# A change to a kernel

A Trainium2 kernel in raw Bass. Each change is traced through the code before it is run; then its result is given, and at the end why.

## The inputs

From the reference program:

~~~python
D_MODEL = 1024
BATCH = 1
SEQ = 256
DEPTH = 2
HEAD_DIM = 64
NSA_HEADS = 4
DIFF_HEADS = 4
FOX_HEADS = 8
NSA_WIDTH = NSA_HEADS * HEAD_DIM
DIFF_WIDTH = DIFF_HEADS * HEAD_DIM
FOX_WIDTH = FOX_HEADS * HEAD_DIM
MIX_WIDTH = NSA_WIDTH + DIFF_WIDTH + FOX_WIDTH
NSA_KV_HEADS = 1
NSA_GROUP = NSA_HEADS // NSA_KV_HEADS
NSA_BRANCHES = 3
CMP_BLOCK = 32
CMP_STRIDE = 16
CMP_HIDDEN = 256
SLC_BLOCK = 64
SLC_TOPK = 16
WINDOW = 512
DIFF_QK_DIM = HEAD_DIM // 2
DIFF_V_DIM = HEAD_DIM
D_FF = 2752
PLE_DIM = 256
ROPE_THETA = 10000.0
QUERY_BLOCK = 128
SLC_QUERY_BLOCK = 32
LN_EPS = 1e-5
NEG_BIG = -1e30
DEEPNORM_ALPHA = (2.0 * DEPTH) ** 0.25
DEEPNORM_BETA = (8.0 * DEPTH) ** -0.25
IN_SPLITS = (
    NSA_WIDTH,
    6 * NSA_KV_HEADS * HEAD_DIM,
    NSA_BRANCHES * NSA_HEADS,
    2 * DIFF_HEADS * DIFF_QK_DIM,
    2 * DIFF_HEADS * DIFF_QK_DIM,
    DIFF_HEADS * DIFF_V_DIM,
    FOX_WIDTH, FOX_WIDTH, FOX_WIDTH,
    FOX_HEADS,
)
IN_COLS = sum(IN_SPLITS)
N_MOD = 9
def setup_inputs(seed=0):
    out = dict(first_inputs(seed))
    for name, value in second_inputs(seed + 1).items():
        if name != "x":
            out[name + "_2"] = value
    return out
def setup_inputs(seed=0):
    import zlib
    import numpy as np
    out = dict(_drawn_inputs(seed))
    spreads = {}
    factors = {'fox_b_f': 51.448,
     'nsa_pos_k': 200.0,
     'nsa_pos_v': 200.0,
     'nsa_phi_k1': 28.798,
     'nsa_phi_k2': 28.361,
     'diff_lambda': 5.678,
     'diff_subln_g': 176.418,
     'ple_b_gate': 22.853,
     'conv_pw1_b_2': 8.0,
     'conv_dw_b_2': 6.09,
     'conv_ln_g_2': 3.005,
     'conv_ln_b_2': 8.0,
     'conv_pw2_b_2': 5.129,
     'attn_sink_2': 8.0,
     'nsa_phi_v1': 3.256,
     'nsa_phi_v2': 2.95}
    for name, (base, spread) in spreads.items():
        noise = np.random.default_rng([zlib.crc32(name.encode()), seed]).standard_normal(out[name].shape)
        drawn = base * np.exp(spread * noise) if base else spread * noise
        out[name] = __import__('jax').numpy.asarray(drawn.astype(out[name].dtype))
    for name, factor in factors.items():
        out[name] = (out[name] * factor).astype(out[name].dtype)
    return out
~~~

## The kernel

This version passes the check below. Parts that the changes do not touch are left out, as marked.

~~~python
import math
from contextlib import ExitStack
import numpy as np
import concourse.bass as bass
from concourse import mybir
P = 128
D = 1024
KT = D // P
S = 256
ST = S // P
DEPTH = 2
FF = 2816
# ... lines 13 to 21 left out
CMP_BLOCK, CMP_STRIDE = 32, 16
NC = (S - CMP_BLOCK) // CMP_STRIDE + 1
HID = 256
# ... lines 25 to 31 stand in the diff
F32 = mybir.dt.float32
F32R = mybir.dt.float32r
ALU = mybir.AluOpType
# ... lines 35 to 37 left out
PROJ_SCALE = [1.0, 1.0, 64 ** -0.5, 32 ** -0.5, 1.0, 64 ** -0.5, 64 ** -0.5, 1.0, 1.0]
V_SLC, V_WIN, V_DIFF, V_FOX, V_ALL = 0, 64, 128, 384, 896
def columns():
# ... lines 41 to 47 stand in the diff
                   (f"fox_b{l}", 1), (f"lam{l}", 4 * 32), (f"subln{l}", 64),
                   (f"ada_b{l}", NMOD * KT), (f"norm_g{l}", 3 * KT)]
    at, place = 0, {}
# ... lines 51 to 54 left out
def lay_constants(inp):
    place, width = columns()
    c = np.zeros((P, width), np.float32)
    def put(name, a, rows=slice(0, P)):
        s, w = place[name]
        c[rows, s:s + w] = a
# ... lines 61 to 81 left out
    inv = (np.float32(10000.0) ** (-np.arange(16, dtype=np.float32) / np.float32(16))).astype(np.float32)
    t = np.arange(S)
    where = np.where((p % 64 < 32)[:, None], (t // 64)[None, :], (t % 64)[None, :]).astype(np.float32)
    ang = where * inv[p % 16][:, None]
    put("ax_cos", np.cos(ang))
    put("ax_sin", np.sin(ang) * np.where(p % 32 < 16, -1.0, 1.0)[:, None])
    seen = (ends[None, None, :] <= np.arange(S).reshape(ST, P).T[:, :, None])
    put("cmp_add", np.where(seen, 0.0, NEG).reshape(P, ST * NC))
# ... lines 90 to 96 stand in the diff
    put("final_g", cols(inp["final_g_2"]))
    put("sink", np.broadcast_to(inp["attn_sink_2"].reshape(1, 16), (P, 16)))
    put("conv_w", inp["conv_dw_w_2"][0].reshape(TAPS, KT, P).transpose(2, 1, 0).reshape(P, KT * TAPS))
    put("conv_b", cols(inp["conv_dw_b_2"][0]))
    put("conv_ln_g", cols(inp["conv_ln_g_2"][0]))
    put("conv_ln_b", cols(inp["conv_ln_b_2"][0]))
    put("pw1_b", cols(inp["conv_pw1_b_2"][0]))
    put("pw2_b", cols(inp["conv_pw2_b_2"][0]))
    for l in range(DEPTH):
        put(f"ln_g{l}", cols(inp["ln_g"][l]))
        put(f"ln_b{l}", cols(inp["ln_b"][l]))
        put(f"ple_b{l}", cols(inp["ple_b_gate"][l]))
# ... lines 109 to 118 left out
def stream():
# ... lines 120 to 230 left out
    at = 0
# ... lines 232 to 244 left out
        elif kind in ("down", "rows"):
# ... lines 246 to 278 left out
class Seen:
    def __init__(self):
        self.at = {}
    def __call__(self, sem, n=1):
        self.at[sem.name] = self.at.get(sem.name, 0) + n
        return self.at[sem.name]
    def now(self, sem):
        return self.at.get(sem.name, 0)
def build(nc, weights, consts, norms, x_in, tokens_in, ctx_in, out, n_quarters):
# ... lines 288 to 290 left out
    with ExitStack() as stack:
        def sb(name, shape, dt=F32):
            return stack.enter_context(nc.sbuf_tensor(name, shape, dt))
        def sem(name):
            return stack.enter_context(nc.semaphore(name))
        ps = stack.enter_context(nc.psum_tensor("ps", [P, 8, 512], F32))
# ... lines 297 to 307 left out
        std = sb("std", [P, 512])
# ... lines 309 to 311 left out
        mod_a = sb("mod_a", [P, 3, KT, 2])
# ... lines 313 to 332 left out
        sums = sb("sums", [P, 32, 2])
# ... lines 334 to 336 left out
        rms = sb("rms", [P, 8])
        moments = sb("moments", [P, ST, 2, 6])
# ... lines 339 to 345 stand in the diff
            return flat[:, start:start + n].rearrange(f"p ({names}) -> p {names}", **dict(zip("abcd", shape)))
        def carve(start, *shape):
# ... lines 348 to 352 left out
        heads = carve(8960, ST, D)
# ... lines 354 to 360 left out
        square = hidden
        wide = hidden[:, KT:2 * KT, :]
        conv_in = carve(0, KT, 2, S + 2 * PAD)
        conv_out = carve(KT * 2 * (S + 2 * PAD), KT, 512)
# ... lines 365 to 369 left out
        def c(name, rows=slice(0, P)):
            s, w = place[name]
            return cst[rows, s:s + w]
# ... lines 373 to 397 left out
        stat_ready = sem("stat_ready")
        y_ready = sem("y_ready")
# ... lines 400 to 405 stand in the diff
        in_ready = sem("in_ready")
        sig_ready = sem("sig_ready")
# ... lines 408 to 499 left out
        def fills_before(l, n):
            return GROUPS * l + 6 * n + (4 if (n, l) != (2, 1) else 6)
        def has_fill(n, l):
            return (n, l) != (2, 1)
# ... lines 504 to 512 left out
            at = S + k % 2 * P
            return x[:, 4 * t + k // 2, at:at + P]
        def turned_x(k):
            return ps[:, 4 + k // 2, k % 2 * S:k % 2 * S + S]
        def y_bank(b):
            return ps[:, 4 + b, :].rearrange("p (t s) -> p t s", t=2)
        def halves(T):
            return [slice(i, i + S) for i in range(0, T, S)]
        def pieces(T):
            return [(k, h, cols) for k in range(KT) for h, cols in enumerate(halves(T))]
        ROPED = (T_KSLC, T_NQ, T_DQ, T_DK)
        FOXES = (T_FQ, T_FQ + 2, T_FK, T_FK + 2)
# ... lines 525 to 589 left out
        class PE:
# ... lines 591 to 609 left out
            def mm(self, out, lhsT, rhs, first, last, **kw):
                return nc.tensor.matmul(out, lhsT, rhs, start=first, stop=last, **kw)
# ... lines 612 to 701 left out
            def rows_product(self, n, lhs, ready):
                def product(t, a, f, w, first, last):
                    rows = slice(t * P, t * P + P)
# ... lines 705 to 714 left out
                ready(n - 1)
# ... lines 716 to 723 left out
                            m.then_inc(y_ready, 1)
            def stat(self, T, bank, ready, src, k):
                self.pe.wait_ge(ready, self.seen(ready))
# ... lines 727 to 741 stand in the diff
                if self.turns:
                    self.pe.wait_ge(cols_taken, self.turns)
                self.turns += 1
                self.pe.wait_ge(rows_taken, self.turns)
                for i in range(4):
                    m = self.mm(ps[:, bank, 2 * i:2 * i + 2], row_buf[:, i * P:i * P + P], c("row_sel"), True, True)
# ... lines 748 to 753 stand in the diff
                    w = self.raw_quarter()
                    strip = slice(32 * (k % 4), 32 * (k % 4) + 32)
                    self.done(self.mm(ps[strip, rows, :], cs[:, k, :], w, k < 4, k >= 4))
                self.fills += 1
            def stream(self, n, bank=5):
                self.pe.wait_ge(masks_ready, 3)
                for _ in range(n):
                    self.mm(ps[:, bank, :], r(ident_r[:]), r(low_r[:].unsqueeze(1).broadcast_to([P, 4, P])), True, True, skip_group_check=True)
            def fills_out(self):
                if self.fills:
                    self.pe.wait_ge(rows_taken, self.fills)
                if self.turns:
                    self.pe.wait_ge(cols_taken, self.turns)
            def post_norm(self, scale, eps, g, b):
# ... lines 768 to 771 left out
                self.fill(2, 3)
# ... lines 773 to 781 left out
                    if k % 2 == 1:
                        m.then_inc(x_turned, 1)
# ... lines 784 to 796 stand in the diff
                self.group([(ps[:, d, 0:S], True) for d in range(4)], S, coming=coming)
                w = [self.raw_quarter() for _ in range(4)]
                p = self.raw_quarter()
                for k in range(2):
                    for a in range(2):
                        for i in range(4):
                            d = 4 * a + i
                            m = self.mm(y_tile(S, d), w[2 * k + a][:, i * P:i * P + P], p[:, k * S:k * S + S], k == 0 and d % 2 == 0, k == 1,
                                        skip_group_check=True)
                        m.then_inc(quarter_done, 2 if k and a else 1)
                for d in range(4, KT):
                    self.pe.wait_ge(sig_ready, self.seen.now(sig_ready) + d - 3)
# ... lines 809 to 813 left out
            def mixer(self, l):
# ... lines 815 to 834 left out
                def swap(t, name, bank):
                    self.mm(ps[:, bank, :], c(name), proj[:, t:t + 2, :], True, True).then_inc(swapped, 1)
                def phi(part):
                    for n in range(4 * part, 4 * part + 4):
                        w = self.raw_quarter()
                        for i in range(2):
                            at = 32 * (2 * (n % 2) + i)
                            m = self.mm(ps[at:at + 32, 6, 0:HID], block_kv[:, 2 * n + i, :], w[:, i * HID:i * HID + HID], n < 2, n >= CMP_BLOCK // 2 - 2,
                                        skip_group_check=True)
# ... lines 844 to 867 left out
                self.mm(ps[0:32, 6, HID:2 * HID], c("sel32"), phi_s, True, True).then_inc(phi_summed, 1)
# ... lines 869 to 923 left out
                def scores(first):
# ... lines 925 to 931 left out
                    for m in range(2):
                        for n, (a, b) in enumerate(((high_at, high_at), (low_at, high_at), (high_at, low_at))):
                            for j in pair:
                                qt, kt, p0, wd, _, _ = JOBS[j][1][m]
                                rows = slice(p0, p0 + wd)
                                self.mm(ps[:, score_bank(j), m * S:m * S + kw], r(a(qt)[rows, 0, own]), r(b(kt)[rows, 0, 0:kw]),
                                        m == 0 and n == 0, False, skip_group_check=True)
                    for j in pair:
                        for m in range(2):
                            p0, wd, _, fh = JOBS[j][1][m][2:]
                            rows = slice(p0, p0 + wd)
                            if fh is not None:
                                self.mm(ps[:, score_bank(j), m * S:m * S + kw], r(pick_r[rows, fh:fh + 1].broadcast_to([64, P])), r(forget_r[rows, 0:kw]),
                                        False, False, skip_group_check=True)
                    for j in pair:
                        both = ps[:, score_bank(j), :].rearrange("p (m k) -> p m k", m=2)[:, :, t * P:kw]
                        self.mm(both, r(ident_r[:]), r(low_r[:].unsqueeze(1).broadcast_to([P, 2, P])), False, True,
                                skip_group_check=True).then_inc(score_ready, 1)
# ... lines 950 to 953 left out
                pe.wait_ge(out_taken, seen.now(out_taken))
# ... lines 955 to 1010 left out
            def conv(self):
                pe, seen = self.pe, self.seen
                coming = self.coming_input(512)
                for n in range(KT):
                    if n >= 2:
                        pe.wait_ge(conv_taken, seen.now(conv_taken) + n - 1)
                    for a in range(2):
                        self.group([(ps[:, 2 * (n % 2) + g, :], True) for g in range(2)], 512, coming=coming if n == 0 else None, halves=(a,))
                        self.fill(6, 7)
                seen(conv_taken, KT)
                self.fill(6, 7)
                self.fill(6, 7)
# ... lines 1023 to 1030 stand in the diff
                for d in range(2, KT):
                    self.tile(y_tile(512, d), 512)
                    self.follow(512, d)
            def attention(self):
                pe, seen = self.pe, self.seen
                i0 = seen.now(in_ready)
                seen(in_ready, 2 * KT)
                self.group([(ps[:, 0, 0:S], True), (ps[:, 0, S:512], False)], S, coming=[i0 + 2 * k + 1 for k in range(KT)])
                pe.wait_ge(in_ready, seen.now(in_ready))
# ... lines 1040 to 1043 left out
                for a in range(4):
                    h, lo = self.quarter()
                    for t in range(4):
                        for i in range(2):
                            k = 2 * a + i
                            m = self.mm3(ps[:, 6 + t // 2, 256 * (t % 2):256 * (t % 2) + 256], self.z(k, slice(t * P, t * P + P)),
                                         (h[:, i * 256:i * 256 + 256], lo[:, i * 256:i * 256 + 256]), k == 0 and t % 2 == 0, k == KT - 1,
                                         skip_group_check=True)
                    self.done(m)
                pe.wait_ge(proj_ready, seen(proj_ready, 6))
                for n in range(4):
                    self.mm(ps[:, n, :], c("swapax"), q_at[:, 2 * n:2 * n + 2, :], True, True).then_inc(swapped, 1)
                self.mm(ps[:, 4, :], c("swapax"), k_at[:, :, 0:S], True, True).then_inc(swapped, 1)
# ... lines 1057 to 1062 left out
                def scores(first):
                    pair = (first, first + 1)
                    for n, (a, b) in enumerate(((zh, zh), (zl, zh), (zh, zl))):
                        for j in pair:
                            t, p, g, i = JOBS2[j]
                            rows = slice(64 * i, 64 * i + 64)
                            at = S * (4 * p + g) + t * P
                            self.mm(ps[:, score_bank(j), :], r(flat(a)[rows, at:at + P]), r(flat(b)[rows, 2048 + 512 * p:2048 + 512 * p + 512]),
                                    n == 0, False, skip_group_check=True)
                    for j in pair:
                        t = JOBS2[j][0]
                        self.mm(ps[:, score_bank(j), P:2 * P] if t == 0 else ps[:, score_bank(j), 0:P], r(ident_r[:]), r((low_r if t == 0 else high_r)[:]),
                                False, True, skip_group_check=True).then_inc(score_ready, 1)
# ... lines 1076 to 1079 left out
                self.fill(7, 4)
                self.turn_heads()
                self.fills_out()
# ... lines 1083 to 1089 stand in the diff
        class Act:
            def __init__(self, act):
                self.act, self.seen = act, Seen()
# ... lines 1093 to 1098 left out
            def f(self, out, in_, func, **kw):
                return nc.scalar.activation(out, in_, func, **kw)
# ... lines 1101 to 1120 left out
            def split_x(self, T):
# ... lines 1122 to 1132 left out
                if not self.q:
# ... lines 1134 to 1137 left out
                    for dst, src in ((ident_r, "ident"), (low_r, "low"), (high_r, "high")):
                        self.f(r(dst[:]), c(src), ACT.Copy).then_inc(masks_ready, 1)
                    self.f(cs[:, :, 0:2], c("csil").rearrange("p (k c) -> p k c", k=KT), ACT.Silu).then_inc(cs_ready, 1)
# ... lines 1141 to 1175 left out
            def fill(self, rows=4, cols=6):
                self.take_rows()
                self.q += KT
                self.rows_at, self.rows_bank = self.q, rows
# ... lines 1180 to 1185 stand in the diff
                    self.f(r(zh[:, k, cols]), self.src[:, k, cols], func, bias=bias(k, h)).then_inc(norm_ready, 1)
                    if n in splits:
                        self.ahead(splits.index(n) - 4)
                self.seen(in_ready, len(pieces(T)))
            def post_norm(self, scale, eps, g, b):
                act, seen = self.act, self.seen
                self.root_first()
                self.fill(2, 3)
                for t in range(ST):
                    act.wait_ge(moments_ready, seen(moments_ready))
                    self.f(root[:, t:t + 1], mean_var[:, t, 1:2], ACT.Sqrt, bias=c("eps")[:, eps:eps + 1]).then_inc(std_ready, 1)
                    act.wait_ge(unit_ready, seen(unit_ready))
                    own = tokens(t) if t == 0 else tokens(t, 2, 2)
                    self.f(own, own, ACT.Identity, bias=unit[:, t, 1:2], scale=unit[:, t, 0:1]).then_inc(normed_by_act, 1)
# ... lines 1200 to 1209 left out
            def pre_norm(self, T, n, l):
# ... lines 1211 to 1214 left out
                for k in range(KT):
# ... lines 1216 to 1219 left out
                    self.f(square[:, k, 0:T], x[:, k, 0:T], ACT.Square).then_inc(sq_ready, 1)
# ... lines 1221 to 1223 left out
                if has_fill(n, l):
                    self.fill(6, 7)
                elif self.taken < fills_before(l, n):
# ... lines 1227 to 1233 stand in the diff
                act.wait_ge(mods_ready, 9 * l + 3 * n + 1)
                self.src = wide
                self.scaled(T, ACT.Identity, lambda k, h: mods[:, 3 * n, k, h:h + 1], (1, 4, 7, 10) if T == 512 else (0, 2, 4, 6))
                self.ahead()
            def ple(self, l):
                self.ahead()
                self.take_rows()
                for d in range(KT):
# ... lines 1242 to 1248 left out
                    self.f(square[:, d, 0:S], ps[:, d % 4, d // 4 * S:d // 4 * S + S], ACT.Sigmoid,
                           bias=c(f"ple_b{l}")[:, d:d + 1]).then_inc(sig_ready, 1)
                if l == DEPTH - 1:
                    self.fill()
            def mixer(self, l):
# ... lines 1254 to 1261 left out
                def foxes(n, bank):
                    self.used(4)
                    self.f(r(high_at(FOXES[n], 2)), ps[:, bank, :].rearrange("p (a s) -> p a s", a=2), ACT.Copy, scale=PROJ_SCALE[5 + n]).then_inc(qk_high, 1)
                for n in range(5):
# ... lines 1266 to 1270 left out
                    else:
                        self.f(proj[:, 2 * n:2 * n + 2, :], ps[:, n % 4, :], ACT.Copy, scale=PROJ_SCALE[n]).then_inc(proj_ready, 1)
                    if n == 2:
# ... lines 1274 to 1276 left out
                        self.f(fl[:, 1, :], fl[:, 0, :], ACT.Exp, scale=-1.0).then_inc(act_step, 1)
                        act.wait_ge(act_step, seen(act_step))
                        self.f(fl[:, 1, :], fl[:, 1, :], ACT.Ln, bias=c("eps", slice(0, 8))[:, 3:4]).then_inc(forget_act, 1)
# ... lines 1280 to 1316 left out
                def exps(j, b):
                    t, maps, _, _ = JOBS[j]
                    for m in range(2):
                        self.f(probs[:, b, m * S:m * S + (t + 1) * P], ps[:, score_bank(j), m * S:m * S + (t + 1) * P], ACT.Exp,
                               bias=neg_max[:, j, m:m + 1], accum_out=sums[:, j, m:m + 1]).then_inc(exp_done, 1)
# ... lines 1322 to 1356 left out
            def gate_of(self, n):
                self.act.wait_ge(quarter_done, self.q + RING)
                if n >= 2:
                    self.act.wait_ge(conv_taken, self.seen.now(conv_taken) + n - 1)
                self.f(gated[:, n % 2, :], ps[:, 2 * (n % 2) + 1, :], ACT.Sigmoid,
                       bias=c("pw1_b")[:, KT + n:KT + n + 1]).then_inc(sig_ready, 1)
            def conv(self):
# ... lines 1364 to 1377 left out
                for n in range(1, KT):
                    act.wait_ge(conv_taken, seen.now(conv_taken) + n + 1)
                    for t in range(SIDES[n]):
# ... lines 1381 to 1383 left out
                        self.f(side[:, at % 4, :].rearrange("p (a s) -> p a s", a=2), conv_in[:, n, :, t:t + S], ACT.Copy,
                               scale=w[:, n, t:t + 1]).then_inc(side_product, 1)
# ... lines 1386 to 1398 left out
                    if n < KT - 1:
                        self.q += 2
                        self.gate_of(n + 1)
                        self.fill(6, 7)
# ... lines 1403 to 1407 left out
                self.ahead()
                for k in range(0, KT, 2):
# ... lines 1410 to 1416 stand in the diff
                    act.wait_ge(act_step, seen(act_step))
                    self.f(r(zh[:, k, :]), conv_out[:, k, :], ACT.Copy).then_inc(norm_ready, 1)
                seen(in_ready, KT)
                self.by_tile = True
            def attention(self):
                act, seen = self.act, self.seen
                for n in range(5):
                    self.used(4)
                    if n < 4:
                        self.f(q_at[:, 2 * n:2 * n + 2, :], ps[:, n, :], ACT.Copy, scale=64 ** -0.5).then_inc(proj_ready, 1)
# ... lines 1427 to 1444 left out
                def exps(j, b):
                    self.f(probs[:, b, :], ps[:, score_bank(j), :], ACT.Exp, bias=neg_max[:, j, 0:1], accum_out=sums[:, j, 0:1]).then_inc(exp_done, 1)
                    t, p, g, i = JOBS2[j]
                    h = 4 * (2 * p + i) + g
                    self.f(sink_e[:, j:j + 1], c("sink")[:, h:h + 1], ACT.Exp, bias=neg_max[:, j, 0:1]).then_inc(sink_ready, 1)
                self.fill(7, 4)
# ... lines 1451 to 1454 left out
            def finish(self):
                act, seen = self.act, self.seen
                self.root_first()
                for k in range(KT):
# ... lines 1459 to 1465 stand in the diff
        class Dve:
            def __init__(self, dve):
# ... lines 1468 to 1484 left out
            def link(self, ins):
                self.steps += 1
                ins.then_inc(dve_step, 1)
                self.dve.wait_ge(dve_step, self.steps)
# ... lines 1489 to 1505 left out
            def stt(self, out, a, s, b, op0, op1):
                return nc.vector.scalar_tensor_tensor(out, a, s, b, op0, op1)
# ... lines 1508 to 1513 left out
            def lows(self, T, src):
                for k, h, cols in pieces(T):
                    self.dve.wait_ge(norm_ready, self.seen(norm_ready))
                    self.tt(r(zl[:, k, cols]), src[:, k, cols], zh[:, k, cols], ALU.subtract).then_inc(in_ready, 1)
            def ffn(self, T, rms=False):
# ... lines 1519 to 1523 left out
                with v.Fori(0, LOOPS) as i:
                    for j in range(STEPS):
# ... lines 1526 to 1531 left out
                        self.tt(h[:, i, j, 0:T], gated[:, j % 2, 0:T], up, ALU.mult).then_inc(hidden_ready, 1)
# ... lines 1533 to 1556 left out
            def take_cols(self, bank):
# ... lines 1558 to 1562 left out
                nc.vector.tensor_copy(mods_raw[:].rearrange("p a k c -> p (a k c)")[:, 8 * g:8 * g + 8], ps[:, bank, 0:8]).then_inc(cols_taken, 1)
# ... lines 1564 to 1566 left out
            def fill(self, rows=4, cols=6):
                self.take_cols(cols)
                self.q += KT
                self.fills += 1
# ... lines 1571 to 1591 left out
            def post_norm(self, scale, eps, g, b):
# ... lines 1593 to 1598 left out
                def moments_of(t, a):
# ... lines 1600 to 1605 left out
                    self.stt(z, z, scale, y, ALU.mult, ALU.add).then_inc(z_ready, 1)
# ... lines 1607 to 1610 left out
                def unit_of(t):
                    v.wait_ge(moments_ready, seen(moments_ready))
                    v.wait_ge(std_ready, seen(std_ready))
                    self.link(nc.vector.reciprocal(unit[:, t, 0:1], root[:, t:t + 1]))
                    self.stt(unit[:, t, 1:2], mean_var[:, t, 0:1], -1.0, unit[:, t, 0:1], ALU.mult, ALU.mult).then_inc(unit_ready, 1)
# ... lines 1616 to 1622 left out
                self.ts(own, own, mean_var[:, 1, 0:1], unit[:, 1, 0:1], ALU.subtract, ALU.mult).then_inc(normed_by_dve, 1)
                for m in range(KT + 1):
                    if m < KT:
                        if m % 2 == 0:
                            v.wait_ge(x_turned, seen(x_turned))
                        self.ts(x[:, m, 0:S], turned_x(m), g[:, m:m + 1], b[:, m:m + 1], ALU.mult, ALU.add).then_inc(shifted, 1)
                    if m >= 1:
# ... lines 1630 to 1634 left out
                            self.ahead(2 * k - 6)
                        if k == 2 and pending:
                            self.take_cols(3)
# ... lines 1638 to 1643 stand in the diff
                    v.wait_ge(ctx_landed, 16)
# ... lines 1645 to 1658 stand in the diff
                    if m < len(items):
                        k, h, cols = items[m]
                        self.stt(wide[:, k, cols], x[:, k, cols], mod_a[:, n, k, h:h + 1], rstd[:, cols], ALU.mult, ALU.mult).then_inc(scaled_ready, 1)
                    if m >= 1:
                        k, h, cols = items[m - 1]
                        v.wait_ge(norm_ready, seen(norm_ready))
                        self.stt(r(zl[:, k, cols]), wide[:, k, cols], mods[:, 3 * n, k, h:h + 1], zh[:, k, cols], ALU.add, ALU.subtract).then_inc(in_ready, 1)
                        if k == 0 and h == per - 1:
                            self.ahead(-4)
                        if k in (1, 3, 5, 7) and h == per - 1:
                            self.ahead(k // 2 - 4)
                if has_fill(n, l) and not early:
                    self.take_cols(7)
                self.ahead()
            def ple(self, l):
# ... lines 1674 to 1676 left out
                for n in range(4):
# ... lines 1678 to 1683 left out
                    self.tt(x[:, 2 * n:2 * n + 2, 0:S], x[:, 2 * n:2 * n + 2, 0:S], square[:, 2 * n:2 * n + 2, 0:S], ALU.add).then_inc(res_ready, 1)
# ... lines 1685 to 1696 left out
            def mixer(self, l):
# ... lines 1698 to 1709 left out
                def foxes(n, bank):
                    v.wait_ge(qk_high, hi0 + 5 + n)
                    self.stt(r(low_at(FOXES[n], 2)), ps[:, bank, :].rearrange("p (a s) -> p a s", a=2), PROJ_SCALE[5 + n], high_at(FOXES[n], 2),
                             ALU.mult, ALU.subtract).then_inc(qk_low, 1)
                def values(n, bank):
                    nc.vector.tensor_copy(val[:, :, 256 * n:256 * n + 256], ps[:, bank, :].rearrange("p (r m) -> p r m", r=2)).then_inc(val_ready, 1)
# ... lines 1716 to 1718 left out
                for half in range(2):
                    rows = slice(64 * half, 64 * half + 64)
# ... lines 1721 to 1723 left out
                    self.tt(block_kv[rows, :, NC * half:NC * half + NC], window, pos, ALU.add).then_inc(blocks_ready, 1)
# ... lines 1725 to 1771 left out
                for i in range(2):
                    src = ps[:, 4 + i, 0:64].rearrange("p (t s c) -> p t s c", t=ST, s=2)[:, :, :, 0:NC]
# ... lines 1774 to 1807 left out
                def take(j, b):
# ... lines 1809 to 1817 left out
                    src = ps[:, 5 + b, 0:2 * P].rearrange("p (m d) -> p m d", m=2)[:, :, 0:64]
# ... lines 1819 to 1822 left out
                    else:
                        half = tmp[:, 0, 0:P].rearrange("p (m d) -> p m d", m=2)
# ... lines 1825 to 1849 left out
            def turn_heads(self):
                v, seen = self.dve, self.seen
                for t in range(ST):
                    for b in range(2):
                        v.wait_ge(heads_ready, seen(heads_ready))
                        rows = slice(t * P, t * P + P)
                        self.tt(r(zl[:, 4 * b:4 * b + 4, rows]), ps[:, 2 * t + b, :].rearrange("p (k q) -> p k q", k=4),
                                zh[:, 4 * b:4 * b + 4, rows], ALU.subtract).then_inc(in_ready, 1)
# ... lines 1858 to 1874 left out
            def residual(self, T, g):
# ... lines 1876 to 1878 left out
                for k, h, cols in pieces(T):
                    if h == 0 and (T == 512 or k % 2 == 0):
                        self.y_wait(T, k if T == 512 else k + 1)
                    self.stt(x[:, k, cols], y_tile(T, k)[:, cols], mods[:, g, k, h:h + 1], x[:, k, cols], ALU.mult, ALU.add).then_inc(res_ready, 1)
                v.wait_ge(res_ready, seen(res_ready, KT * T // S))
            def conv(self):
# ... lines 1885 to 1890 left out
                def gate(n):
                    v.wait_ge(sig_ready, seen(sig_ready))
                    self.stt(conv_in[:, n, :, PAD:PAD + S], ps[:, 2 * (n % 2), :].rearrange("p (a s) -> p a s", a=2), c("pw1_b")[:, n:n + 1],
                             gated[:, n % 2, :].rearrange("p (a s) -> p a s", a=2), ALU.add, ALU.mult).then_inc(conv_taken, 1)
# ... lines 1895 to 1909 left out
                for n in range(KT):
                    acc = ps[:, 4 + n % 2, :].rearrange("p (a s) -> p a s", a=2)
                    part = conv_out[:, n, :].rearrange("p (a s) -> p a s", a=2)
# ... lines 1913 to 1918 left out
                    for t in range(first, TAPS):
# ... lines 1920 to 1932 left out
                        if n >= KT - 2 and t == TAPS - 4 or n == 0 and t in (3, PAD - 1, 17, 24, TAPS - 1) or 0 < n < KT - 2 and t in (first + 6, TAPS - 4):
# ... lines 1934 to 1937 left out
                v.wait_ge(stat_ready, seen(stat_ready))
                for k in range(0, KT, 2):
                    self.tt(conv_out[:, k:k + 2, :], conv_out[:, k:k + 2, :], ps[:, 0, :].unsqueeze(1).broadcast_to([P, 2, 512]), ALU.subtract).then_inc(dev_ready, 1)
# ... lines 1941 to 1951 stand in the diff
                        self.tt(r(zl[:, k, :]), conv_out[:, k, :], zh[:, k, :], ALU.subtract).then_inc(in_ready, 1)
                self.link(self.tt(cmp_s[:], c("pw2_b"), mods[:, 5, :, 0], ALU.mult))
                self.link(self.tt(cmp_m[:], c("pw2_b"), mods[:, 5, :, 1], ALU.mult))
                for k, h, cols in pieces(512):
                    i = self.ts(x[:, k, cols], x[:, k, cols], (cmp_s, cmp_m)[h][:, k:k + 1], None, ALU.add)
                self.link(i)
# ... lines 1958 to 1964 left out
            def attention(self):
# ... lines 1966 to 1973 left out
                for n in range(6):
                    v.wait_ge(qk_high, seen(qk_high))
                    at = slice(512 * n, 512 * n + 512)
                    src = q_at[:, 2 * n:2 * n + 2, :].rearrange("p a b -> p (a b)") if n < 4 else k_at[:, n - 4, :]
                    self.tt(r(flat(zl)[:, at]), src, flat(zh)[:, at], ALU.subtract).then_inc(qk_low, 1)
# ... lines 1979 to 1981 left out
                def maxima(j, b):
# ... lines 1983 to 1985 left out
                    self.ts(neg_max[:, j, 0:1], coef[:, j, 0:1], c("sink")[:, h:h + 1], -1.0, ALU.max, ALU.mult).then_inc(max_ready, 1)
                def copy(j, b):
                    nc.vector.tensor_copy(probs_t[:, b, :], ps[:, 3 + b, :]).then_inc(probs_t_ready, 1)
                def take(j, b):
# ... lines 1990 to 1992 left out
                    self.link(self.tt(sums[:, j, 0:1], sums[:, j, 0:1], sink_e[:, j:j + 1], ALU.add))
                    self.link(nc.vector.reciprocal(coef[:, j, 1:2], sums[:, j, 0:1]))
                    v.wait_ge(out_ready, seen(out_ready))
                    self.ts(heads[:, t, 64 * h:64 * h + 64], ps[:, 5 + b, 0:64], coef[:, j, 1:2], None, ALU.mult).then_inc(out_taken, 1)
                self.jobs(len(JOBS2), maxima, copy, take)
                self.ts(rms[:, 0:1], coef[:, 0, 0:1], 1.0, None, ALU.mult).then_inc(heads_whole, 1)
                self.fill(7, 4)
                self.turn_heads()
# ... lines 2001 to 2010 stand in the diff
            stages(Dve(dve))
        @block.gpsimd
        def _(pool):
            pool.dma_start(x[:, :, S:512], tokens_in).then_inc(tokens_landed, 16)
            first = 0
            for kind, key, _, n, _ in stream():
# ... lines 2017 to 2024 left out
            for m in range(2 * DEPTH):
# ... lines 2026 to 2028 left out
                for t in range(ST):
                    nc.gpsimd.tensor_tensor(tokens(t), tokens(t), norm_gb[:, 0], ALU.mult).then_inc(pool_step, 1)
# ... lines 2031 to 2041 left out
            for n in range(1, KT):
                part = conv_out[:, n, :]
                for t in range(SIDES[n]):
# ... lines 2045 to 2048 left out
                    if t == 0:
                        nc.gpsimd.tensor_scalar(part, side[:, at % 4, :], c("conv_b")[:, n:n + 1], None, ALU.add).then_inc(side_added, 1)
                    else:
                        nc.gpsimd.tensor_tensor(part, part, side[:, at % 4, :], ALU.add).then_inc(side_added, 1)
# ... lines 2053 to 2058 left out
            pool.dma_start(out, wide[:, :, 0:S]).then_inc(stored, 16)
# ... lines 2060 to 2081 left out
~~~

## The check

Each version is built for the chip and then run in the instruction-level simulator with its race detector on. The run must end, and the outputs must be finite and agree with the reference within bounds. A version can fail by a data race, a semaphore race, a deadlock, NaN or inf, wrong values, a read of memory that it has not written, or a refusal by the build. The simulator fills memory that was never written with NaN and refuses most reads of bytes that still belong to an earlier tile.

## Change 1, to the kernel above

~~~diff
--- before.py
+++ after.py
@@ -25,7 +25,6 @@
 TAPS = 31
 SIDES = (0, 7, 9, 9, 9, 9, 9, 13)
 LATE_FILLS = 3
-WARM = 18
 PAD = (TAPS - 1) // 2
 NMOD = 9
 PITCH = 32
@@ -41,7 +40,7 @@
     widths = [("ident", P), ("swap64", P), ("swap32", P), ("swapax", P), ("mean", P), ("row_sel", 2), ("low", P), ("high", P),
               ("nsa_cos", S), ("nsa_sin", S), ("diff_cos", S), ("diff_sin", S), ("ax_cos", S), ("ax_sin", S),
               ("cmp_add", ST * NC), ("cmp_mul", ST * NC), ("kc_cos", NC), ("kc_sin", NC),
-              ("eps", 4), ("pick", 8), ("sel32", 32), ("csil", KT * 2), ("final_g", KT), ("sink", 16), ("conv_w", KT * TAPS),
+              ("eps", 6), ("pick", 8), ("sel32", 32), ("csil", KT * 2), ("final_g", KT), ("sink", 16), ("conv_w", KT * TAPS),
               ("conv_b", KT), ("conv_ln_g", KT), ("conv_ln_b", KT), ("pw1_b", 2 * KT), ("pw2_b", KT)]
     for l in range(DEPTH):
         widths += [(f"ln_g{l}", 3 * KT), (f"ln_b{l}", 3 * KT), (f"ple_b{l}", KT), (f"pos{l}", CMP_BLOCK),
@@ -90,7 +89,7 @@
     put("cmp_mul", np.where(seen, 1.0, 0.0).reshape(P, ST * NC))
     put("pick", (p[:, None] % 32 == np.arange(8)[None, :]).astype(np.float32))
     put("sel32", (p[:, None] % 32 == np.arange(32)[None, :]).astype(np.float32))
-    put("eps", np.array([4e-5, 1e-5, 1e-6, 1.0], np.float32))
+    put("eps", np.array([4e-5, 1e-5, 1e-6, 1.0, 1e-6 / D, 0.0], np.float32))
     def cols(a):
         return a.reshape(-1, P).T
     put("csil", np.stack([cols(inp["c_2"]), cols(inp["c_ctx_2"])], -1).reshape(P, KT * 2))
@@ -339,7 +338,6 @@
         mean_var = sb("mean_var", [P, ST, 2])
         root = sb("root", [P, ST])
         unit = sb("unit", [P, ST, 2])
-        rstd = std
         def carve_of(flat, start, *shape):
             n = int(np.prod(shape))
             names = " ".join("abcd"[:len(shape)])
@@ -400,6 +398,8 @@
         dev_ready = sem("dev_ready")
         sq_ready = sem("sq_ready")
         std_ready = sem("std_ready")
+        recip_ready = sem("recip_ready")
+        rstd_ready = sem("rstd_ready")
         scaled_ready = sem("scaled_ready")
         norm_ready = sem("norm_ready")
         shifted = sem("shifted")
@@ -727,15 +727,26 @@
                 m = self.mm(ps[:, bank, 0:T], c("mean"), src[:, k, 0:T], k == 0, k == KT - 1, skip_group_check=True)
                 if k == KT - 1:
                     m.then_inc(stat_ready, 1)
+            def power(self, T, bank, k):
+                n = T // 4
+                for j in range(4):
+                    m = self.mm(ps[32 * j:32 * j + 32, bank, 0:n], c("mean")[:, 0:32], square[:, k, j * n:j * n + n], k == 0, k == KT - 1,
+                                skip_group_check=True)
+                if k == KT - 1:
+                    m.then_inc(stat_ready, 1)
+            def power_of(self, T, k):
+                self.pe.wait_ge(sq_ready, self.seen(sq_ready))
+                self.power(T, 0, k)
+            def spread(self, T, bank):
+                n = T // 4
+                self.pe.wait_ge(recip_ready, self.seen(recip_ready))
+                for j in range(4):
+                    rows = slice(32 * j, 32 * j + 32)
+                    m = self.mm(ps[:, bank, j * n:j * n + n], c("mean", rows), std[rows, 0:n], True, True)
+                m.then_inc(rstd_ready, 1)
             def follow(self, T, d):
                 if d >= 2:
-                    self.stat(T, 0, sq_ready, square, d - 2)
-            def stats(self, T, bank, ready, per, src):
-                for k in range(KT):
-                    if k % 2 == 0:
-                        self.pe.wait_ge(ready, self.seen(ready, per))
-                    m = self.mm(ps[:, bank, 0:T], c("mean"), src[:, k, 0:T], k == 0, k == KT - 1)
-                m.then_inc(stat_ready, 1)
+                    self.power_of(T, d - 2)
             def turn_rows(self, bank):
                 if self.turns == self.fills:
                     return
@@ -748,6 +759,8 @@
                 m.then_inc(rows_turned, 1)
             def fill(self, rows=4, cols=6):
                 self.turn_rows(cols)
+                self.fill_rows(rows)
+            def fill_rows(self, rows):
                 if self.fills == 0:
                     self.pe.wait_ge(cs_ready, 1)
                 for k in range(KT):
@@ -784,13 +797,17 @@
                 self.stream(4, 0)
             def pre_norm(self, T, n, l):
                 for k in range(KT) if (n, l) == (0, 0) else (6, 7):
-                    self.stat(T, 0, sq_ready, square, k)
+                    self.power_of(T, k)
                 if has_fill(n, l):
-                    self.fill(6, 7)
-                if self.turns < fills_before(l, n):
+                    self.turn_rows(7)
+                elif self.turns < fills_before(l, n):
                     self.turn_rows(3)
                 assert self.turns >= fills_before(l, n)
-                self.stream(WARM + (8 if T == 512 else 0))
+                self.stream(2)
+                self.spread(T, 4)
+                if has_fill(n, l):
+                    self.fill_rows(6)
+                self.stream(4 if has_fill(n, l) else 12)
             def ple(self, l):
                 coming = self.coming_input(S)
                 self.fills_out()
@@ -1023,8 +1040,13 @@
                 for k in range(KT):
                     self.stat(512, 0, z_ready, conv_out, k)
                 self.stream(12, 2)
-                self.stats(512, 1, sq_ready, 1, square)
-                self.stream(20, 2)
+                for k in range(KT):
+                    if k % 2 == 0:
+                        pe.wait_ge(sq_ready, seen(sq_ready))
+                    self.power(512, 1, k)
+                self.stream(6, 2)
+                self.spread(512, 5)
+                self.stream(14, 2)
                 coming = self.coming_input(S)
                 self.fills_out()
                 self.group([(y_tile(512, d), True) for d in range(2)], 512, coming=coming)
@@ -1083,7 +1105,8 @@
                 self.square_product(S)
             def finish(self):
                 for k in (6, 7):
-                    self.stat(S, 0, sq_ready, square, k)
+                    self.power_of(S, k)
+                self.spread(S, 4)
         @block.tensor
         def _(pe):
             stages(PE(pe))
@@ -1180,6 +1203,8 @@
                 self.fills += 1
             def root_first(self):
                 self.f(spare[:], c("eps")[:, 0:1], ACT.Sqrt)
+            def roots_of(self, T, bank):
+                self.f(std[:, 0:T // 4], ps[:, bank, 0:T // 4], ACT.Sqrt, bias=c("eps")[:, 4:5], scale=1.0 / D).then_inc(std_ready, 1)
             def scaled(self, T, func, bias, splits):
                 for n, (k, h, cols) in enumerate(pieces(T)):
                     self.act.wait_ge(scaled_ready, self.seen(scaled_ready))
@@ -1227,7 +1252,7 @@
                     self.take_rows()
                 self.ahead(-7 if T == 512 else -5)
                 act.wait_ge(stat_ready, seen(stat_ready))
-                self.f(std[:, 0:T], ps[:, 0, 0:T], ACT.Sqrt, bias=c("eps")[:, 2:3]).then_inc(std_ready, 1)
+                self.roots_of(T, 0)
                 self.ahead(-5)
                 self.take_rows()
                 self.ahead(-4)
@@ -1410,7 +1435,7 @@
                     act.wait_ge(dev_ready, seen(dev_ready))
                     self.f(square[:, k:k + 2, :], conv_out[:, k:k + 2, :], ACT.Square).then_inc(sq_ready, 1)
                 act.wait_ge(stat_ready, seen(stat_ready, 2))
-                self.f(std[:], ps[:, 1, :], ACT.Sqrt, bias=c("eps")[:, 2:3]).then_inc(std_ready, 1)
+                self.roots_of(512, 1)
                 for k in range(KT):
                     act.wait_ge(scaled_ready, seen(scaled_ready))
                     self.f(conv_out[:, k, :], conv_out[:, k, :], ACT.Silu, bias=c("conv_ln_b")[:, k:k + 1]).then_inc(act_step, 1)
@@ -1459,7 +1484,7 @@
                     act.wait_ge(res_ready, seen(res_ready))
                     self.f(square[:, k, 0:S], x[:, k, 0:S], ACT.Square).then_inc(sq_ready, 1)
                 act.wait_ge(stat_ready, seen(stat_ready))
-                self.f(std[:, 0:S], ps[:, 0, 0:S], ACT.Sqrt, bias=c("eps")[:, 2:3]).then_inc(std_ready, 1)
+                self.roots_of(S, 0)
         @block.scalar
         def _(act):
             stages(Act(act))
@@ -1638,6 +1663,9 @@
                         if k in (3, 5, 7):
                             self.ahead(k // 2 - 4)
                 self.ahead()
+            def recip_of(self, T):
+                self.dve.wait_ge(std_ready, self.seen(std_ready))
+                nc.vector.reciprocal(std[:, 0:T // 4], std[:, 0:T // 4]).then_inc(recip_ready, 1)
             def pre_norm(self, T, n, l):
                 v, seen = self.dve, self.seen
                 if (n, l) == (0, 0):
@@ -1645,14 +1673,15 @@
                 early = self.taken < fills_before(l, n)
                 if has_fill(n, l):
                     self.filled()
+                self.recip_of(T)
                 if early:
                     self.take_cols(7 if has_fill(n, l) else 3)
                 assert self.taken >= fills_before(l, n)
                 self.ahead(-7 if T == 512 else -5)
                 v.wait_ge(mods_ready, 9 * l + 3 * n + 2)
-                v.wait_ge(std_ready, seen(std_ready))
+                v.wait_ge(rstd_ready, seen(rstd_ready))
                 seen(stat_ready)
-                self.link(nc.vector.reciprocal(rstd[:, 0:T], std[:, 0:T]))
+                rstd = ps[:, 4, 0:T]
                 items = pieces(T)
                 per = T // S
                 for m in range(len(items) + 1):
@@ -1941,11 +1970,12 @@
                 self.ahead()
                 v.wait_ge(dev_ready, seen(dev_ready, 4))
                 seen(stat_ready)
-                v.wait_ge(std_ready, seen(std_ready))
-                self.link(nc.vector.reciprocal(rstd[:], std[:]))
+                self.recip_of(512)
+                v.wait_ge(rstd_ready, seen(rstd_ready))
+                rstd = ps[:, 5, :]
                 for m in range(KT + 1):
                     if m < KT:
-                        self.stt(conv_out[:, m, :], conv_out[:, m, :], c("conv_ln_g")[:, m:m + 1], rstd[:], ALU.mult, ALU.mult).then_inc(scaled_ready, 1)
+                        self.stt(conv_out[:, m, :], conv_out[:, m, :], c("conv_ln_g")[:, m:m + 1], rstd, ALU.mult, ALU.mult).then_inc(scaled_ready, 1)
                     if m >= 1:
                         k = m - 1
                         v.wait_ge(norm_ready, seen(norm_ready))
@@ -2001,10 +2031,10 @@
                 self.last_product()
             def finish(self):
                 v, seen = self.dve, self.seen
-                v.wait_ge(std_ready, seen(std_ready))
-                self.link(nc.vector.reciprocal(rstd[:, 0:S], std[:, 0:S]))
+                self.recip_of(S)
+                v.wait_ge(rstd_ready, seen(rstd_ready))
                 for k in range(KT):
-                    i = self.stt(wide[:, k, 0:S], x[:, k, 0:S], c("final_g")[:, k:k + 1], rstd[:, 0:S], ALU.mult, ALU.mult)
+                    i = self.stt(wide[:, k, 0:S], x[:, k, 0:S], c("final_g")[:, k:k + 1], ps[:, 4, 0:S], ALU.mult, ALU.mult)
                 i.then_inc(result_ready, 1)
         @block.vector
         def _(dve):
~~~

### Trace

1. Hunks in order.
 - `WARM` is removed.
 - Constant `eps` widens 4 to 6, adding `1e-6 / D` and `0.0`.
 - The alias `rstd = std` is removed.
 - Semaphores `recip_ready` and `rstd_ready` are added.
 - PE gets `power`, `power_of` and `spread`, `follow` uses `power_of`, and `stats` is removed.
 - `fill` splits into `turn_rows` and `fill_rows`.
 - PE `pre_norm` sums into bank 0, spreads into bank 4, then fills into bank 6.
 - PE `conv` sums into bank 1 and spreads into bank 5.
 - PE `finish` uses banks 0 and 4.
 - ACT gets `roots_of`, used three times.
 - DVE gets `recip_of`, and its scaling reads PSUM.

2. Scale. Is the arithmetic still rstd? The filling of `mean` is left out. Its old use, a matmul whose result went straight to Sqrt with eps, implies 1/D in every entry. `power` then gives m = mean of squares. `roots_of` gives sqrt(m/1024 + 1e-6/1024), which is sqrt(m+1e-6)/32. The reciprocal is 32/sqrt(m+1e-6). `spread` contracts 32 equal rows with 1/1024: 32·32/1024 = 1. The result equals the old rstd, and the conv site also used `[:, 2:3]`, 1e-6. This closes exactly.

3. Layout. For T=512, n=128: j=0 puts tokens 0..127 on partitions 0..31, and j=3 puts 384..511 on 96..127. `spread` sends rows 32j.. to columns j·128... For T=256, n=64 and the columns end at 256. ACT reads `[:, 0:T // 4]`, all 128 partitions, and the four strips wrote all of them. Token order is kept.

4. Written-bits. In `power` each j starts with `k == 0`. The Trainium skill's PSUM page gives the cleared region as the bank times the quadrants written, so strip 1 does not clear strip 0; k=1..7 accumulate and k=7 signals. In `spread` each of four matmuls clears all of bank 4's bits while leaving data, and none accumulates later. The four groups are open and closed at once by `True, True`, as in `ps[:, bank, 2 * i:2 * i + 2]` of `turn_rows`. No partial sum is lost.

5. Operands. `lhsT` is [128,32] into 32 partitions at 0/32/64/96, which are legal column tiles. In `spread` K=32 at partitions 0/32/64/96 matches `rhs` at the same rows. Four row tiles write one bank: the PSUM page warns that different row tiles of one mode into one bank and quadrant can collide on silicon. Does that fail here? `scores` in the mixer writes `ps[:, score_bank(j), m * S:...]` with `rows` taken from each map's own `p0`, though the other j comes between and the `JOBS` values are left out. The instructions are all on one in-order queue, and whether the simulator flags this is not shown, so some risk stays open. DVE reads `rstd` as its only PSUM tensor operand, and the per-partition scalar is in SBUF. ACT scale and bias are ordinary.

6. The `std` chain. ACT writes, `std_ready` +1; DVE waits, inverts in place, `recip_ready` +1; PE waits, reads, `rstd_ready` +1 on the fourth matmul. MATMULs complete in program order by the TensorE page, so the last increment covers all four. On the next norm, PE issues its `stat_ready` signal after that spread, and ACT waits for it before rewriting `std`. DVE's in-place access precedes `recip_ready`, which precedes the spread. Reuse is ordered. Counts: each norm, the conv and the finish add exactly one to each new semaphore on both sides. `stat_ready` still gains one per power sum, so `seen(stat_ready, 2)` in conv still counts mean plus power.

7. Bank 4 before the spread. Who last touched it? DVE reads of `turned_x` or `y_tile` precede its own `recip_of` in program order, and `res_ready` also feeds ACT's squares. ACT's pending `take_rows` stands in `fill(6, 7)`, ahead of `roots_of`, whose `std_ready` reaches DVE and then PE. Both are ordered before the write.

8. Bank 4 after the spread. DVE reads it through the last scaled product, interleaved with `in_ready`. PE meanwhile runs `fill_rows(6)` in bank 6 and `stream` in its default bank 5. Then the next group starts on the first `in_ready`. Conv uses banks 0 and 1; attention uses bank 0, then `pe.wait_ge(in_ready, seen.now(in_ready))` closes all. The mixer and ffn opening groups are left out; the mixer's projection reads `ps[:, n % 4, :]`, banks 0..3. No printed line writes bank 4 too early.

9. Added `stream(2)` before the spread writes bank 5. The last readers of bank 5 are DVE residual reads or, ahead of the first `pre_norm`, `ple`'s read of `y_bank(1)`, and the last `sq_ready` follows every one. This closes.

10. Conv. Bank 5 held `acc` for n=7, read and written by DVE before `recip_of`. `stream(6, 2)` and `stream(14, 2)` avoid it. `group` for `y_tile` d=0,1 needs all eight `in_ready` increments before tiles d≥2 start, by which time all eight scaled products are done. The mapping of `y_tile(512, d)` is left out; d as bank d fits `y_bank`. Bank 1 receives the power sum, read by ACT before `std_ready`, and the group comes after the spread, so its write to bank 1 is ordered.

11. Deadlock. PE now holds `fill_rows(6)` behind `recip_ready`. DVE runs `filled()` then `recip_of`, ahead of `take_cols`. PE's `turn_rows(7)` waits only for older `cols_taken` and for `rows_taken`, which ACT supplies at the latest in `fill(6, 7)`, before the root. ACT's `take_rows()` for the new fill comes after `roots_of`. One doubt remains: ACT's `self.ahead(-7 if T == 512 else -5)` stands before the root, with `q` already advanced by 8. If it needs slots freed by this fill, ACT waits for PE and PE for ACT. The body of `ahead` is left out, so this cannot be followed. The growing arguments -7, -5, -4 up to 0 read either as spread-out work or as slots freed.

12. Names. `WARM`, `stats` and `rstd` have no remaining printed use; DVE defines `rstd` locally where it reads it. `c("eps")[:, 4:5]` was written by the widened `put`. `turn_rows` with its `elif` gives the same turn count as the assert needs, and DVE's `early` chooses banks 7 or 3 alike.

13. Weighing. The arithmetic, layout, semaphore counts and bank reuse close on printed lines. The riskiest new access is DVE reading bank 4 while PE goes on, held by `rstd_ready` and the low banks of the next group. The residual doubt is ACT's `ahead` before the root, a possible deadlock, with row tiles sharing a bank behind it. A pass is the forecast.

Verdict before the run: it passes the check (chance of passing: 66 in 100).

### Result

The version failed with a data race.

~~~text
PsumBankConflict: PSUM bank conflict (core 0): PE WRITE(ps) and the earlier PE WRITE(ps) both use PSUM bank 4, partitions 0-31, and nothing orders them: the earlier instruction is PE instruction #8235 and engine PE is only synchronized with PE instructions through #8228. PSUM collision: two Tensor Engine matmuls from different row tiles (stationary operands at SBUF partitions 0 and 32, tiling mode 32x128) write the same PSUM bank quadrant (partitions 0-127 and 0-127) without ordering. The PE array runs different row tiles of one tiling mode concurrently; on trn2 this is NRT error 1004 (PSUM_COLLISION) at 4 or more fp32 columns per matmul and silently wrong sums at 1-2 columns.
Prior Instruction I-10031 :  PE Matmult wait:S[recip_ready]>=1 out=[dt.float32@ps_set+2048:[[4096, 128], [1, 128]]] in=[dt.float32@std_set:[[512, 32], [1, 128]], dt.float32@cst_set+512:[[3660, 32], [1, 128]]] start_tensor_calc=True stop_tensor_calc=True tile_size=(32, 128) tile_position=(0, 0) 
Current Instruction I-10032 :  PE Matmult out=[dt.float32@ps_set+2176:[[4096, 128], [1, 128]]] in=[dt.float32@std_set+16384:[[512, 32], [1, 128]], dt.float32@cst_set+117632:[[3660, 32], [1, 128]]] start_tensor_calc=True stop_tensor_calc=True tile_size=(32, 128) tile_position=(32, 0) 
~~~

## Trying a fix

Step 5 named this hazard but left it open. In `spread`, I-10031 at `tile_position=(0, 0)` and I-10032 at `(32, 0)` both write bank 4, all partitions. Disjoint columns do not separate them, and queue order is not ordering here. A completion wait between row tiles is one repair; `spread` also serves conv's bank 5 and `finish`.

~~~diff
--- before.py
+++ after.py
@@ -401,4 +401,5 @@
         recip_ready = sem("recip_ready")
         rstd_ready = sem("rstd_ready")
+        spread_step = sem("spread_step")
         scaled_ready = sem("scaled_ready")
         norm_ready = sem("norm_ready")
@@ -744,4 +745,7 @@
                     rows = slice(32 * j, 32 * j + 32)
                     m = self.mm(ps[:, bank, j * n:j * n + n], c("mean", rows), std[rows, 0:n], True, True)
+                    if j < 3:
+                        m.then_inc(spread_step, 1)
+                        self.pe.wait_ge(spread_step, self.seen(spread_step))
                 m.then_inc(rstd_ready, 1)
             def follow(self, T, d):
~~~

Each of the first three matmuls completes before PE issues the next row tile, so no two tiles write the bank together. The fourth still adds the single `rstd_ready` that DVE counts. The new semaphore is raised and awaited only by PE, three per spread, so its waits cannot deadlock. The remaining risk is a fault hidden by the first stop: ACT's left-out `ahead` body in later norms, where `fill_rows(6)` now follows the root, or an early write to bank 4. Chance of passing: 77 in 100.

The patched version passed the check.

The run bears out the cause. The three waits in `spread` cure the fault at all its call sites: each row tile completes before the next one writes the bank. They give up the overlap of the four products and keep the rest of the change. A wait is needed only because the four row tiles share a bank; a bank of its own for each row tile would also keep their writes apart. No deadlock or early write to bank 4 showed in the later norms. The patched version was not run on a chip.

## Why change 1 failed

The deciding rule is in the message and on the Trainium skill's PSUM page: different row tiles may not access one bank at the same time, and software must order them.

Before the change, `stat` and `stats` contracted over all 128 partitions of `c("mean")`, so every product of a sum used the whole height of the array and the sums had no second row tile.

A chip would meet the fault too: `spread` writes 128 or 64 columns per matmul, and from 4 columns up the message and that page both give error 1004.

The trace in hindsight. Step 5 stated the right hazard ("Four row tiles write one bank") and then left it as an open risk: "The instructions are all on one in-order queue", with the mixer's `scores` as precedent. In-order issue and completion does not stop overlap. The Trainium skill's TensorE page has matmuls on distinct row groups start about 4 ns apart and run concurrently. The printed `rows = slice(32 * j, 32 * j + 32)` beside a fixed `bank` was enough to forecast a failure.

The precedent could not be checked: the `JOBS` values are left out, so the row tiles of the mixer's `scores` are not shown. In the printed attention `scores`, `rows = slice(64 * i, 64 * i + 64)` depends only on the job, so the three products of one job keep one row tile.

Step 6's in-order completion covers the semaphore, not the collision. Step 13 called DVE's read of bank 4 the riskiest new access, when it was PE's own writes there, and ranked an unfollowed doubt about `ahead` above this fault. The `self.ahead(-7 if T == 512 else -5)` calls stand unchanged in the patched version, whose run ended, so that doubt did not come true.

To carry over. When a change puts matmuls of one tiling mode on different row groups of the array, check that any two from different row groups writing the same PSUM bank and quadrant have a completion wait or an explicit drain between them; disjoint columns and program order are not enough.
